# Column layout of the latent RMS-norm statistics in the per-group front of the MLA, memory cross-attention and PEER layer, at two blocks per group

A Trainium2 kernel in raw Bass, reviewed for correctness before it was run.

## The reference

~~~python
import math
import jax, jax.numpy as jnp
from jax import lax
import numpy as np
D_MODEL = 1024
BATCH = 1
SEQ = 1024
DEPTH = 1
MEM_LEN = 256
MLA_HEADS = 8
QK_NOPE_DIM = 64
QK_ROPE_DIM = 32
V_HEAD_DIM = 64
Q_LORA_RANK = 384
KV_LORA_RANK = 256
MLA_OUT = MLA_HEADS * V_HEAD_DIM
CONV_GROUPS = 8
CONV_DIM = 512
CONV_WIDTH = 3
GROUP_DIM = 64
MIX_WIDTH = MLA_OUT + CONV_DIM
IN_PROJ_COLS = Q_LORA_RANK + KV_LORA_RANK + QK_ROPE_DIM + 3 * CONV_DIM
ROPE_THETA = 10000.0
Q_BLOCK = 128
X_HEADS = 4
X_HEAD_DIM = D_MODEL // X_HEADS
PEER_HEADS = 8
PEER_KEYS = 128
PEER_EXPERTS = PEER_KEYS * PEER_KEYS
PEER_QDIM = 128
PEER_TOPK = 16
PEER_BLOCK = 128
EPS = 1e-6
kernel_name = 'hybrid_mla_shortconv_memxattn_peer'
def rmsnorm(t, g):
    tf = t.astype(jnp.float32)
    tf = tf * lax.rsqrt(jnp.mean(tf * tf, axis=-1, keepdims=True) + EPS)
    return (tf * g.astype(jnp.float32)).astype(t.dtype)
def rope_tables(positions, dim, dtype):
    inv = ROPE_THETA ** (-jnp.arange(0, dim, 2, dtype=jnp.float32) / dim)
    ang = positions.astype(jnp.float32)[..., None] * inv
    return jnp.cos(ang).astype(dtype), jnp.sin(ang).astype(dtype)
def apply_rope(t, cos, sin):
    half = t.shape[-1] // 2
    t1, t2 = t[..., :half], t[..., half:]
    return jnp.concatenate([t1 * cos - t2 * sin, t2 * cos + t1 * sin], axis=-1)
def mla_branch(c_q, c_kv, k_rope_raw, cos, sin, g_q, w_uq, g_kv, w_ukv):
    B, S, _ = c_q.shape
    q = (rmsnorm(c_q, g_q) @ w_uq).reshape(B, S, MLA_HEADS, QK_NOPE_DIM + QK_ROPE_DIM)
    q_nope = q[..., :QK_NOPE_DIM]
    q_rope = apply_rope(q[..., QK_NOPE_DIM:], cos[:, :, None, :], sin[:, :, None, :])
    kv = (rmsnorm(c_kv, g_kv) @ w_ukv).reshape(B, S, MLA_HEADS, QK_NOPE_DIM + V_HEAD_DIM)
    k_nope = kv[..., :QK_NOPE_DIM]
    v = kv[..., QK_NOPE_DIM:]
    k_rope = apply_rope(k_rope_raw, cos, sin)
    scale = 1.0 / math.sqrt(QK_NOPE_DIM + QK_ROPE_DIM)
    kpos = jnp.arange(S)
    def block(i):
        start = i * Q_BLOCK
        qn = lax.dynamic_slice_in_dim(q_nope, start, Q_BLOCK, axis=1)
        qr = lax.dynamic_slice_in_dim(q_rope, start, Q_BLOCK, axis=1)
        s = (jnp.einsum('bqhd,bkhd->bhqk', qn, k_nope)
             + jnp.einsum('bqhd,bkd->bhqk', qr, k_rope)).astype(jnp.float32) * scale
        qpos = start + jnp.arange(Q_BLOCK)
        mask = kpos[None, :] <= qpos[:, None]
        s = jnp.where(mask[None, None], s, -jnp.inf)
        p = jax.nn.softmax(s, axis=-1).astype(v.dtype)
        return jnp.einsum('bhqk,bkhd->bqhd', p, v)
    o = lax.map(block, jnp.arange(S // Q_BLOCK))
    return jnp.transpose(o, (1, 0, 2, 3, 4)).reshape(B, S, MLA_OUT)
def short_conv_branch(gate_b, gate_c, hx, conv_w):
    z = gate_c * hx
    zc = lax.conv_general_dilated(
        z, conv_w[:, None, :].astype(z.dtype), window_strides=(1,),
        padding=[(CONV_WIDTH - 1, 0)], dimension_numbers=('NWC', 'WIO', 'NWC'),
        feature_group_count=CONV_DIM)
    return gate_b * zc
def mixer_block(xn, cos, sin, w_in, g_q, w_uq, g_kv, w_ukv, conv_w, g_out, w_o):
    B, S, _ = xn.shape
    proj = xn @ w_in
    o1 = Q_LORA_RANK
    o2 = o1 + KV_LORA_RANK
    o3 = o2 + QK_ROPE_DIM
    o4 = o3 + CONV_DIM
    o5 = o4 + CONV_DIM
    y_mla = mla_branch(proj[..., :o1], proj[..., o1:o2], proj[..., o2:o3],
                       cos, sin, g_q, w_uq, g_kv, w_ukv)
    y_conv = short_conv_branch(proj[..., o3:o4], proj[..., o4:o5], proj[..., o5:], conv_w)
    y = jnp.concatenate([y_mla, y_conv], axis=-1).reshape(B, S, MIX_WIDTH // GROUP_DIM, GROUP_DIM)
    y = rmsnorm(y, g_out.reshape(MIX_WIDTH // GROUP_DIM, GROUP_DIM)).reshape(B, S, MIX_WIDTH)
    return y @ w_o
def memory_xattn(hn, memn, w_xq, w_xkv, w_xo):
    B, S, D = hn.shape
    M = memn.shape[1]
    q = (hn @ w_xq).reshape(B, S, X_HEADS, X_HEAD_DIM)
    kv = (memn @ w_xkv).reshape(B, M, 2, X_HEADS, X_HEAD_DIM)
    k, v = kv[:, :, 0], kv[:, :, 1]
    s = jnp.einsum('bshd,bmhd->bhsm', q, k).astype(jnp.float32) / math.sqrt(X_HEAD_DIM)
    p = jax.nn.softmax(s, axis=-1).astype(v.dtype)
    o = jnp.einsum('bhsm,bmhd->bshd', p, v).reshape(B, S, D)
    return o @ w_xo
def peer_ffn(hn, w_pq, sub_keys, u_experts, v_experts):
    B, S, D = hn.shape
    T = B * S
    xt = hn.reshape(T, D)
    q = (xt @ w_pq).reshape(T, PEER_HEADS, 2, PEER_QDIM // 2)
    s = jnp.einsum('thcd,hcnd->thcn', q, sub_keys).astype(jnp.float32)
    s_top, i_top = lax.top_k(s, PEER_TOPK)
    cand_s = (s_top[:, :, 0, :, None] + s_top[:, :, 1, None, :]).reshape(T, PEER_HEADS, PEER_TOPK * PEER_TOPK)
    cand_i = (i_top[:, :, 0, :, None] * PEER_KEYS + i_top[:, :, 1, None, :]).reshape(T, PEER_HEADS, PEER_TOPK * PEER_TOPK)
    best_s, best_pos = lax.top_k(cand_s, PEER_TOPK)
    experts = jnp.take_along_axis(cand_i, best_pos, axis=-1)
    gates = jax.nn.softmax(best_s, axis=-1).astype(hn.dtype)
    nb = T // PEER_BLOCK
    def block(args):
        xb, eb, gb = args
        u_sel = jnp.take(u_experts, eb, axis=0)
        a = jax.nn.gelu(jnp.einsum('td,thkd->thk', xb, u_sel)) * gb
        v_sel = jnp.take(v_experts, eb, axis=0)
        return jnp.einsum('thk,thkd->td', a, v_sel)
    out = lax.map(block, (xt.reshape(nb, PEER_BLOCK, D),
                          experts.reshape(nb, PEER_BLOCK, PEER_HEADS, PEER_TOPK),
                          gates.reshape(nb, PEER_BLOCK, PEER_HEADS, PEER_TOPK)))
    return out.reshape(B, S, D)
def setup_inputs(seed: int = 0) -> dict:
    key = jax.random.key(seed)
    ks = iter(jax.random.split(key, 32))
    f32 = jnp.float32
    def nrm(shape, scale):
        return jax.random.normal(next(ks), shape, f32) * scale
    def gain(shape):
        return 1.0 + 0.02 * jax.random.normal(next(ks), shape, f32)
    L = DEPTH
    x = jax.random.normal(next(ks), (BATCH, SEQ, D_MODEL), f32)
    mem = jax.random.normal(next(ks), (BATCH, MEM_LEN, D_MODEL), f32)
    offs = jax.random.randint(next(ks), (BATCH, 1), 0, 1024, dtype=jnp.int32)
    positions = offs + jnp.arange(SEQ, dtype=jnp.int32)[None, :]
    return {
        'x': x,
        'mem': mem,
        'positions': positions,
        'g_mix': gain((L, D_MODEL)),
        'w_in': nrm((L, D_MODEL, IN_PROJ_COLS), D_MODEL ** -0.5),
        'g_q': gain((L, Q_LORA_RANK)),
        'w_uq': nrm((L, Q_LORA_RANK, MLA_HEADS * (QK_NOPE_DIM + QK_ROPE_DIM)), Q_LORA_RANK ** -0.5),
        'g_kv': gain((L, KV_LORA_RANK)),
        'w_ukv': nrm((L, KV_LORA_RANK, MLA_HEADS * (QK_NOPE_DIM + V_HEAD_DIM)), KV_LORA_RANK ** -0.5),
        'conv_w': nrm((L, CONV_WIDTH, CONV_DIM), CONV_WIDTH ** -0.5),
        'g_out': gain((L, MIX_WIDTH)),
        'w_o': nrm((L, MIX_WIDTH, D_MODEL), MIX_WIDTH ** -0.5),
        'g_x': gain((L, D_MODEL)),
        'g_mem': gain((L, D_MODEL)),
        'w_xq': nrm((L, D_MODEL, D_MODEL), D_MODEL ** -0.5),
        'w_xkv': nrm((L, D_MODEL, 2 * D_MODEL), D_MODEL ** -0.5),
        'w_xo': nrm((L, D_MODEL, D_MODEL), D_MODEL ** -0.5),
        'g_ffn': gain((L, D_MODEL)),
        'w_pq': nrm((L, D_MODEL, PEER_HEADS * PEER_QDIM), D_MODEL ** -0.5),
        'sub_keys': nrm((L, PEER_HEADS, 2, PEER_KEYS, PEER_QDIM // 2), (PEER_QDIM // 2) ** -0.5),
        'u_experts': nrm((L, PEER_EXPERTS, D_MODEL), D_MODEL ** -0.5),
        'v_experts': nrm((L, PEER_EXPERTS, D_MODEL), PEER_HEADS ** -0.5),
        'g_final': gain((D_MODEL,)),
    }
def reference(x, mem, positions, g_mix, w_in, g_q, w_uq, g_kv, w_ukv, conv_w, g_out, w_o,
              g_x, g_mem, w_xq, w_xkv, w_xo, g_ffn, w_pq, sub_keys, u_experts, v_experts, g_final):
    cos, sin = rope_tables(positions, QK_ROPE_DIM, x.dtype)
    h = x
    for l in range(DEPTH):
        h = h + mixer_block(rmsnorm(h, g_mix[l]), cos, sin, w_in[l], g_q[l], w_uq[l],
                            g_kv[l], w_ukv[l], conv_w[l], g_out[l], w_o[l])
        h = h + memory_xattn(rmsnorm(h, g_x[l]), rmsnorm(mem, g_mem[l]),
                             w_xq[l], w_xkv[l], w_xo[l])
        h = h + peer_ffn(rmsnorm(h, g_ffn[l]), w_pq[l], sub_keys[l], u_experts[l], v_experts[l])
    return rmsnorm(h, g_final)
_drawn_inputs = setup_inputs
def setup_inputs(seed=0):
    import zlib
    import numpy as np
    out = dict(_drawn_inputs(seed))
    spreads = {}
    factors = {'g_q': 3.173, 'g_out': 2.716, 'g_x': 8.0, 'g_mem': 8.0, 'g_ffn': 22.886, 'g_final': 7.96}
    for name, (base, spread) in spreads.items():
        noise = np.random.default_rng([zlib.crc32(name.encode()), seed]).standard_normal(out[name].shape)
        drawn = base * np.exp(spread * noise) if base else spread * noise
        out[name] = __import__('jax').numpy.asarray(drawn.astype(out[name].dtype))
    for name, factor in factors.items():
        out[name] = (out[name] * factor).astype(out[name].dtype)
    return out
~~~

## The kernel before

This version read memory that it had not written, or went out of bounds:

~~~text
RuntimeError: Attempt to read data for sbuf tensor std_65 (id: 22) accessed memory that's partially uninitialized
~~~

Parts that the change does not touch are left out, as marked.

~~~python
import math
from contextlib import ExitStack
import concourse.bass as bass
from concourse import mybir
F32 = mybir.dt.float32
BF16 = mybir.dt.bfloat16
U32 = mybir.dt.uint32
I32 = mybir.dt.int32
ALU = mybir.AluOpType
ACT = mybir.ActivationFunctionType
AX_X = mybir.AxisListType.X
P = 128
SEQ = 1024
D = 1024
KT = D // P
BLOCKS = SEQ // P
MEM = 256
HEADS = 8
NOPE, ROPE, VDIM = 64, 32, 64
HALF = ROPE // 2
QK = NOPE + ROPE
QRANK, KVRANK = 384, 256
QT, KVT = QRANK // P, KVRANK // P
LT = QT + KVT
CONV = 512
TAPS = 3
GROUPS, GDIM = 16, 64
XHEADS, XDIM = 4, 256
PHEADS, PKEYS, PDIM = 8, 128, 64
TOPK = 16
EXPERTS = PHEADS * TOPK
EPS = 1e-6
NEG = -1e30
LOWEST = -3e38
ROUNDER = 1.5 * 2 ** 23
TURN_PARTS = (6.28125, 0.0019350051879882812, 2 * math.pi - 6.28125 - 0.0019350051879882812)
PI_BELOW = 3.1415925
HALFC = 512
HB = 2
NG = BLOCKS // HB
GT = HB * P
HH = HB * HEADS
WRING = 3
WCHUNK = 2048
RING = 6
RECTS = [(0, 1, 16), (1, 1, 8), (2, 2, 5), (4, 4, 3), (8, 8, 1)]
CAND = sum(ni * nj for _, ni, nj in RECTS)
PB = 3
PASSES = 2
DENSE = PB * PASSES
GTOK = 4
SUB = 16
SUBS = PB * P // SUB
BATCHES = P // GTOK
G_JOBS = BATCHES + 1
JA = 3
GROUP = 8
GROUPS_N = PKEYS // GROUP
VRING = 6
URING = 7
RRING = 9
CHUNK = 2
LOAD_AT = 64
ROOM = {"xT": 1, "c": 3, "gc": 5, "hx": 5, "gb": 3, "qk": 6, "head": 2, "wo": 4, "ca": 4, "cb": 4, "pq": 5, "ps": 1}
TOPK_PIECE = 4
FOURTH_AT, FIFTH_AT = 44, 86
POOL_CONSTS = 25
LATENTS = [(0, 2), (2, 1), (3, 2)]
G_MIX, G_Q, G_KV, G_OUT, G_X, G_MEM = 0, KT, KT + QT, KT + QT + KVT, 2 * KT + QT + KVT, 3 * KT + QT + KVT
G_COLS = 4 * KT + QT + KVT
def block_chunks(w):
    return ([(w["w_cq"], c, 4 * QRANK) for c in range(2)]
            + [(w["w_ckvr"], c, 4 * (KVRANK + ROPE)) for c in range(2)]
            + [(w["w_conv"], c, WCHUNK) for c in range(6)]
            + [(w["w_uq"], c, QT * QRANK) for c in range(2)]
# ... lines 76 to 81 left out
C_CQ, C_CKVR, C_CONV, C_UQ, C_UKV, C_O, C_A, C_B, C_PQ, C_KEYS = 0, 2, 4, 10, 12, 13, 17, 21, 25, 29
CHUNKS = 30
FOLDS = [("kv", 0), ("kv", 1), ("a", 0), ("a", 1), ("kv", 2), ("kv", 3), ("b", 0), ("b", 1)]
FOLD_CHUNKS = 2 * len(FOLDS)
# ... lines 86 to 119 left out
JOBS = bank_jobs()
JOB = {(part, stage, i): n for n, (part, stage, i, _) in enumerate(JOBS)}
EMPTIER = [who for *_, who in JOBS]
COUNT = [EMPTIER[:n + 1].count(who) for n, who in enumerate(EMPTIER)]
# ... lines 124 to 137 left out
CHUNK_LAST = chunk_last_jobs()
KB = 1024
FIRST_BYTE = 16512
LAST_BYTE = 229344
def layer_kernel(nc, w, out):
    ctx = ExitStack()
    with ctx:
# ... lines 145 to 148 left out
        def sem(name):
            return ctx.enter_context(nc.semaphore(name))
        def dram(name, shape):
            return nc.dram_tensor(name, shape, F32, kind="Internal").ap()
# ... lines 153 to 179 left out
        ss = const("ss", [P, 16])
        std = const("std", [P, 24])
        rinv = const("rinv", [P, 24])
        oss = const("oss", [P, HB, HEADS])
        nmx = const("nmx", [P, 4])
# ... lines 185 to 209 left out
        T = at("T", 88.75, [P, KT, GT])
# ... lines 211 to 265 left out
        ps = ctx.enter_context(nc.psum_tensor("ps", [P, 8, HALFC], F32))
# ... lines 267 to 278 left out
        bank_set = sem("bank_set")
        act_out = sem("act_out")
        dve_out = sem("dve_out")
        root_set = sem("root_set")
        scaled_set = sem("scaled_set")
        fold_stored = [sem(f"fold_stored{s}") for s in range(2)]
        sq_set = sem("sq_set")
        latr_set = sem("latr_set")
        gsq_set = sem("gsq_set")
        yc_set = sem("yc_set")
# ... lines 289 to 339 left out
        def emptied(eng, part, stage, i):
            n = JOB[part, stage, i]
            eng.wait_ge(act_out if EMPTIER[n] == "A" else dve_out, COUNT[n])
        def chunk_no(g, c):
            return FOLD_CHUNKS + g * CHUNKS + c
# ... lines 345 to 365 left out
        def _(sp):
# ... lines 367 to 381 left out
            def front(g):
# ... lines 383 to 386 left out
                sp.wait_ge(hn_set, (g + 1) * HB)
                both = slice(g * HB, (g + 1) * HB)
                sp.dma_start(hn_park[both].rearrange("b p d -> p b d"), hn[:]).then_inc(hn_parked, 16)
                sp.dma_start(h_park[both].rearrange("b p d -> p b d"), h[:]).then_inc(h_parked, 16)
                if g + 1 < NG:
                    sp.wait_ge(h_parked, 16 * (g + 1))
# ... lines 393 to 510 left out
        def _(act):
            def root(dst, src, width, times=1.0, bias=0):
                return act.activation(dst, src, ACT.Sqrt, bias=eps[:, bias:bias + 1], scale=times / width)
            def folds():
                for n, (kind, part) in enumerate(FOLDS):
                    if kind == "kv":
# ... lines 517 to 519 left out
                        act.copy(dst[:, k0:k0 + 2, :], bank("m", kind, 2 * part).rearrange("p (k m) -> p k m", k=2))\
                            .then_inc(act_out, 1)
                        continue
                    for q in range(2):
# ... lines 524 to 527 left out
                        for k in (0, 2):
                            i = 8 * part + 4 * q + k
                            filled(act, "m", kind, i)
                            gain = gcol[:, G_X + 4 * q + k:G_X + 4 * q + k + 1] if kind == "a" else 1.0
                            act.activation(fold[q][:, k, :], bank("m", kind, i), ACT.Copy, scale=gain).then_inc(act_out, 1)
                        emptied(act, "m", kind, 8 * part + 4 * q + 2)
                        emptied(act, "m", kind, 8 * part + 4 * q + 3)
                        act.dma_start(w["cross_" + kind][c], fold[q][:].rearrange("p k m -> p (k m)"))\
                            .then_inc(fold_stored[q], 16)
            def weights_out(b):
                p, first = b // PB, b * G_JOBS
                act.wait_ge(gate_in, b + 1)
                act.activation(gate[:, b, :], gate[:, b, :], ACT.Exp)
                act.wait_ge(dot_set, (b + 1) * EXPERTS)
                act.activation(dots[:, b % 4, :], dots[:, b % 4, :], ACT.Gelu_apprx_tanh).then_inc(val_in, 1)
                act.wait_ge(g_set, first + 1)
                act.copy(selT[:, b % 2].rearrange("p s t -> p (s t)"), ps[:, 6 + first % 2, 0:3 * P]).then_inc(g_out, 1)
                act.drain()
                yield
                def one_hots(k):
                    m = b * BATCHES + k
                    if m >= JA:
                        pm = m - JA
                        act.wait_ge(g_set, pm // BATCHES * G_JOBS + pm % BATCHES + 2)
                    for t in range(GTOK):
                        tok = k * GTOK + t
                        act.activation(onehot[:, m % JA, 0, t, :], iota[:], ACT.Abs, bias=selT[:, b % 2, 1, tok:tok + 1])
                    act.drain()
                    act.activation(onehot[:, m % JA, 0].rearrange("p t j -> p (t j)"),
                                   onehot[:, m % JA, 0].rearrange("p t j -> p (t j)"), ACT.Relu, bias=ones[:, 0:1],
                                   scale=-1.0).then_inc(j_set, 1)
                def evict(k):
                    n = first + 1 + k
                    sub = b % PB * (P // SUB) + k // (SUB // GTOK)
                    slot = sub % 2
                    t0 = k % (SUB // GTOK) * GTOK
                    if t0 == 0 and p * SUBS + sub >= 2:
                        act.wait_ge(gs_stored[slot], 16 * ((p * SUBS + sub) // 2))
                    act.wait_ge(g_set, n + 1)
                    act.copy(gates_s[:, slot, :, t0:t0 + GTOK, :].rearrange("p n t i -> p t n i"),
                             ps[:, 6 + n % 2, :].rearrange("p (t n i) -> p t n i", t=GTOK, n=GROUPS_N)).then_inc(g_out, 1)
                    if t0 + GTOK == SUB:
                        act.wait_ge(g_out, n + 1)
                        act.dma_start(gd[p, sub], gates_s[:, slot].rearrange("p n t i -> p n (t i)")).then_inc(gs_stored[slot], 16)
                for k in range(BATCHES):
                    one_hots(k)
                    if k:
                        evict(k - 1)
                    yield
                evict(BATCHES - 1)
            def front(g, work):
                act.wait_ge(x_in, 16 * (g + 1))
                for b in range(HB):
                    act.drain()
                    act.activation(junk[:], h[:, b, :], ACT.Square, accum_out=ss[:, b:b + 1])
                act.drain()
                root(std[:, 0:HB], ss[:, 0:HB], D).then_inc(root_set, 1)
                for i, (first, n) in enumerate(LATENTS):
                    filled(act, g, "c", i)
                    two = bank(g, "c", i)[:, 0:n * GT].rearrange("p (m t) -> p m t", m=n)
                    act.activation(sq[:, first:first + n, :], two, ACT.Square).then_inc(sq_set, 1)
                    for m in range(n):
                        ins = act.activation(lat[:, first + m, :], two[:, m, :], ACT.Copy,
                                             scale=gcol[:, G_Q + first + m:G_Q + first + m + 1])
                    ins.then_inc(act_out, 1)
                filled(act, g, "kr", 0)
                act.copy(krs[:].rearrange("p b r -> p (b r)"), bank(g, "kr", 0)[:, 0:HB * ROPE]).then_inc(act_out, 1)
                for i in range(2):
                    filled(act, g, "gc", i)
                    act.copy(gcb[:, 2 * i:2 * i + 2, :].rearrange("p m t -> p (m t)"), bank(g, "gc", i)).then_inc(act_out, 1)
                filled(act, g, "ss", 0)
                both = bank(g, "ss", 0)
                root(std[:, 4:4 + HB], both[:, 0:HB], QRANK, QK, 1)
                root(std[:, 8:8 + HB], both[:, HB:2 * HB], KVRANK).then_inc(act_out, 1)
                for i in range(2):
                    emptied(act, g, "gb", i)
                    act.activation(gsq[:, 2 * i:2 * i + 2, :], T2[:, 4 + 2 * i:6 + 2 * i, :], ACT.Square).then_inc(gsq_set, 1)
                act.wait_ge(latr_set, g + 1)
                for b in range(HB + 1):
                    if b < HB:
                        tile = qk[b % 2]
                        for s in range(2):
                            filled(act, g, "q", 2 * b + s)
                            act.activation(tile[:, 4 * s:4 * s + 4, :],
                                           bank(g, "q", 2 * b + s)[:, 0:QRANK].rearrange("p (h d) -> p h d", h=4),
                                           ACT.Copy, scale=rinv[:, 4 + b:5 + b]).then_inc(act_out, 1)
                        for s in range(2):
                            filled(act, g, "kv", 2 * b + s)
                            kv = bank(g, "kv", 2 * b + s).rearrange("p (h d) -> p h d", h=4)
                            act.activation(tile[:, HEADS + 4 * s:HEADS + 4 * s + 4, 0:NOPE], kv[:, :, 0:NOPE], ACT.Copy,
                                           scale=rinv[:, 8 + b:9 + b])
                            act.activation(vals[:, g * HB + b, s * 4 * VDIM:(s + 1) * 4 * VDIM]
                                           .rearrange("p (h d) -> p h d", h=4), kv[:, :, NOPE:], ACT.Copy,
                                           scale=rinv[:, 8 + b:9 + b]).then_inc(act_out, 1)
                        filled(act, g, "gss", b)
                        root(gsq[:, 2 * b:2 * b + 2, :].rearrange("p m t -> p (m t)"), bank(g, "gss", b), GDIM).then_inc(act_out, 1)
                    if b:
                        for s in range(2):
                            i = 2 * (b - 1) + s
                            filled(act, g, "qT", i)
                            act.copy(qT[:, 4 * s:4 * s + 4, tokens(b - 1)],
                                     bank(g, "qT", i)[0:QK, :].rearrange("p (h t) -> p h t", h=4)).then_inc(act_out, 1)
                        for s in range(2):
                            i = 2 * (b - 1) + s
                            filled(act, g, "kT", i)
                            first = (g * HB + b - 1) * P
                            act.copy(kT[:, 4 * s:4 * s + 4, first:first + P],
                                     bank(g, "kT", i)[0:QK, :].rearrange("p (h t) -> p h t", h=4)).then_inc(act_out, 1)
                def exps(i):
                    n = key_blocks(g, i) * P
                    act.wait_ge(max_set, g * HH + i + 1)
                    act.activation(probs[:, i % 3, 0:n], head_scores(i, n), ACT.Exp, bias=nmx[:, i % 4:i % 4 + 1],
                                   accum_out=rsum[:, i // HEADS, i % HEADS:i % HEADS + 1]).then_inc(prob_set, 1)
                def turned(i):
                    n = key_blocks(g, i) * P
                    m = min(n, HALFC)
                    act.wait_ge(turn0_set, g * HH + i + 1)
                    if i >= 2:
                        act.wait_ge(weigh_set, g * HH + i - 1)
                    act.copy(probT[:, i % 2, 0:m], ps[:, 4 if g >= NG // 2 else 4 + i % 2, 0:m]).then_inc(pt0_set, 1)
                    if n > HALFC:
                        act.wait_ge(turn1_set, (g - NG // 2) * HH + i + 1)
                        act.copy(probT[:, i % 2, HALFC:n], ps[:, 5, 0:n - HALFC]).then_inc(pt1_set, 1)
                def heads_out(b):
                    act.wait_ge(weigh_set, g * HH + 8 * b + 8)
                    act.copy(ot[:, b, :], ps[:, 6 + b % 2, :])
                    act.activation(osq[:, b, :], ps[:, 6 + b % 2, :], ACT.Square).then_inc(o_out, 1)
                for i in range(HH + 4):
                    if i < HH:
                        exps(i)
                    if 2 <= i < HH + 2:
                        turned(i - 2)
                    if i >= 11 and (i - 11) % 8 == 0:
                        heads_out((i - 11) // 8)
                act.wait_ge(oss_set, g + 1)
                act.activation(orin[:], ostd[:], ACT.Sqrt, scale=1.0 / VDIM).then_inc(root_set, 1)
                for i in range(2 * HB):
                    if i >= HB:
                        emptied(act, g, "wo", i)
                        act.drain()
                        act.activation(junk[:], h[:, i - HB, :], ACT.Square, accum_out=ss[:, 4 + i - HB:5 + i - HB])
                    take(work, 2)
                act.drain()
                root(std[:, 12:12 + HB], ss[:, 4:4 + HB], D, XDIM, 2).then_inc(root_set, 1)
                for i in range(2 * HB):
                    filled(act, g, "hT", i)
                    act.copy(T[:, 4 * (i % 2):4 * (i % 2) + 4, tokens(i // 2)],
                             bank(g, "hT", i).rearrange("p (k t) -> p k t", k=4)).then_inc(act_out, 1)
                    take(work, 2)
                for i in range(2 * HB):
                    half, b = i // HB, i % HB
                    act.wait_ge(xmax_set, g * 2 * HB + i + 1)
                    for hh in range(2):
                        hd = 2 * half + hh
                        ins = act.activation(xprobs[:, b, hd * MEM:(hd + 1) * MEM],
                                             bank(g, "ca", i)[:, hh * MEM:(hh + 1) * MEM], ACT.Exp,
                                             bias=xbias[:, b, hd:hd + 1], scale=rinv[:, 12 + b:13 + b],
                                             accum_out=xsum[:, b, hd:hd + 1])
                    ins.then_inc(act_out, 1)
                    take(work, 2)
                for i in range(2 * HB):
                    filled(act, g, "pT", i)
                    act.copy(T2[:, 4 * (i % 2):4 * (i % 2) + 4, tokens(i // 2)],
                             bank(g, "pT", i).rearrange("p (k t) -> p k t", k=4)).then_inc(act_out, 1)
                    take(work, 2)
                for i in range(2 * HB):
# ... lines 694 to 698 left out
                act.drain()
                root(std[:, 16:16 + HB], ss[:, 8:8 + HB], D).then_inc(root_set, 1)
                for i in range(2 * HB):
                    filled(act, g, "nT", i)
                    act.copy(T[:, 4 * (i % 2):4 * (i % 2) + 4, tokens(i // 2)],
                             bank(g, "nT", i).rearrange("p (k t) -> p k t", k=4)).then_inc(act_out, 1)
                    take(work, 2)
                for i in range(4):
                    filled(act, g, "pq", i)
                    act.copy(T2[:, 2 * i:2 * i + 2, :].rearrange("p m t -> p (m t)"), bank(g, "pq", i)).then_inc(act_out, 1)
                    take(work, 2)
                act.wait_ge(hn_parked, 16 * (g + 1))
                for i in range(4 * HB):
                    b, j = i // 4, i % 4
                    filled(act, g, "ps", i)
                    first = (j % 2 * PHEADS + j // 2 * 4) * PKEYS
                    act.copy(scores_s[:, b, first:first + HALFC], bank(g, "ps", i)).then_inc(act_out, 1)
                    take(work, 2)
                rest_of(work)
# ... lines 718 to 720 left out
            def final_roots(p):
# ... lines 722 to 725 left out
                act.drain()
                root(fstd[:, 0:PB], fss[:, 0:PB], D).then_inc(froot_set, 1)
            def store_pass(p):
                act.wait_ge(out_set, p * PB + PB)
# ... lines 730 to 738 left out
            act.drain()
            root(std[:, 20:22], ss[:, 12:14], D).then_inc(root_set, 1)
            folds()
            for g in range(NG):
# ... lines 743 to 750 left out
            for b in range(DENSE, BLOCKS):
# ... lines 752 to 767 left out
                act.drain()
                root(fstd[:, 4 + r:5 + r], fss[:, 4 + r:5 + r], D).then_inc(froot_set, 1)
                act.wait_ge(out_set, b + 1 if b + 1 == BLOCKS else PB + 1)
                act.dma_start(out[b * P:(b + 1) * P, :], acc_r[:]).then_inc(r_stored, 16)
        @block.tensor
        def _(pe):
            def open_bank(part, stage, i):
                n = JOB[part, stage, i]
                if n >= RING:
                    pe.wait_ge(act_out if EMPTIER[n - RING] == "A" else dve_out, COUNT[n - RING])
                return ps[:, n % RING, :]
            def turn(part, stage, i, src, tiles=4, rows=P):
# ... lines 780 to 855 left out
            def front(g, work):
# ... lines 857 to 859 left out
                emptied(pe, g, "xT", 2 * HB - 1)
                lats = [(C_CQ, m * P, QRANK) for m in range(QT)] + [(C_CKVR, m * P, KVRANK + ROPE) for m in range(KVT)]
                for i, (first, n) in enumerate(LATENTS):
                    features(g, "c", i, lats[first:first + n])
                dst = open_bank(g, "kr", 0)
                for b in range(HB):
                    for k in range(KT):
                        first = k % 4 * (KVRANK + ROPE) + KVRANK
                        mm = pe.matmul(dst[:, b * ROPE:(b + 1) * ROPE], T[:, k, tokens(b)],
                                       chunk(chunk_no(g, C_CKVR + k // 4))[:, first:first + ROPE],
# ... lines 870 to 1056 left out
        def _(dve):
# ... lines 1058 to 1137 left out
            def products(b):
                for k in range(EXPERTS):
# ... lines 1140 to 1143 left out
                    dve.tensor_tensor_reduce(out=urows[:, n % URING, :], in0=urows[:, n % URING, :], in1=hnb[:, b % 2, :],
                                             scale=1.0, scalar=0.0, op0=ALU.mult, op1=ALU.add,
                                             accum_out=dots[:, b % 4, k:k + 1]).then_inc(dot_set, 1)
                    yield
# ... lines 1148 to 1158 left out
            def normalise_gates(b):
                g3 = gate[:, b, :].rearrange("p (h k) -> p h k", h=PHEADS)
                dve.tensor_reduce(gsum[:], g3, AX_X, ALU.add)
                dve.drain()
                dve.reciprocal(grin[:], gsum[:])
                dve.drain()
                dve.tensor_tensor(g3, g3, grin[:].unsqueeze(2).to_broadcast([P, PHEADS, TOPK]), ALU.mult)
# ... lines 1166 to 1168 left out
                normalise_gates(b)
                if b:
                    dve.wait_ge(g_set, (b - 1) * G_JOBS + 1)
                dve.tensor_scalar(pair_f[:, 0, :], pair_h[:, b, 0, :], 1.0, None, ALU.mult)
                dve.tensor_scalar(pair_f[:, 1, :], pair_h[:, b, 1, :], -1.0, None, ALU.mult)
                dve.tensor_tensor(dots[:, b % 4, :], dots[:, b % 4, :], gate[:, b, :], ALU.mult)
                dve.drain().then_inc(val_set, 1)
                yield
                for k in range(BATCHES):
                    n = b * BATCHES + k
                    if k == 0:
                        dve.wait_ge(g_out, b * G_JOBS + 1)
                    if n >= JA:
                        m = n - JA
                        dve.wait_ge(g_set, m // BATCHES * G_JOBS + m % BATCHES + 2)
                    for t in range(GTOK):
                        tok = k * GTOK + t
                        ins = dve.tensor_scalar(onehot[:, n % JA, 1, t, :], iota[:], selT[:, b % 2, 0, tok:tok + 1],
                                                selT[:, b % 2, 2, tok:tok + 1], ALU.is_equal, ALU.mult)
                    ins.then_inc(a_set, 1)
                    yield
            def first_two():
                yield from weighted(0)
                yield from weighted(1)
            def folds():
                for n, (kind, part) in enumerate(FOLDS):
                    if kind == "kv":
                        dst = (xkT, xvT)[part // 2]
                        k0 = 4 * (part % 2) + 2
                        filled(dve, "m", kind, 2 * part + 1)
                        dve.tensor_copy(dst[:, k0:k0 + 2, :], bank("m", kind, 2 * part + 1).rearrange("p (k m) -> p k m", k=2))\
                            .then_inc(dve_out, 1)
                        continue
                    for q in range(2):
                        stage = 2 * (part if kind == "a" else 2 + part) + q
                        if stage >= 2:
                            dve.wait_ge(fold_stored[q], 16 * (stage // 2))
                        for k in (1, 3):
                            i = 8 * part + 4 * q + k
                            filled(dve, "m", kind, i)
                            if kind == "a":
                                dve.tensor_scalar(fold[q][:, k, :], bank("m", kind, i),
                                                  gcol[:, G_X + 4 * q + k:G_X + 4 * q + k + 1], None, ALU.mult).then_inc(dve_out, 1)
                            else:
                                dve.tensor_copy(fold[q][:, k, :], bank("m", kind, i)).then_inc(dve_out, 1)
            def gains(first, tiles):
                return gcol[:, first:first + tiles].unsqueeze(2).to_broadcast([P, tiles, P])
            def add_to_h(g, stage, i):
                half, b = i // HB, i % HB
                filled(dve, g, stage, i)
                dve.tensor_tensor(h[:, b, half_cols(half)], h[:, b, half_cols(half)], bank(g, stage, i), ALU.add)\
                    .then_inc(dve_out, 1)
            def front(g, work, made):
                dve.wait_ge(root_set, 1 + g * 4 + 1)
                dve.reciprocal(rinv[:, 0:HB], std[:, 0:HB])
                dve.drain()
                if g:
                    for s in range(HB):
                        dve.wait_ge(scores_out[s], 16 * g)
                for b in range(HB):
                    dve.tensor_scalar(xs[:, b, :], h[:, b, :], rinv[:, b:b + 1], None, ALU.mult).then_inc(scaled_set, 1)
                for i in range(2 * HB):
                    b, q = i // 2, i % 2
                    take(work, ROOM["xT"])
                    filled(dve, g, "xT", i)
                    dve.tensor_tensor(T[:, 4 * q:4 * q + 4, tokens(b)], bank(g, "xT", i).rearrange("p (k t) -> p k t", k=4),
                                      gains(G_MIX + 4 * q, 4), ALU.mult).then_inc(dve_out, 1)
                take(work, 3 * ROOM["c"])
                take(work, ROOM["gc"])
                emptied(dve, g, "ss", 0)
                dve.reciprocal(rinv[:, 4:12], std[:, 4:12]).then_inc(latr_set, 1)
                dve.tensor_copy(z[:, :, 0:2], zt[:])
                for i in range(2):
                    filled(dve, g, "hx", i)
                    emptied(dve, g, "gc", i)
                    dve.tensor_tensor(z[:, 2 * i:2 * i + 2, 2:], gcb[:, 2 * i:2 * i + 2, :],
                                      bank(g, "hx", i).rearrange("p (m t) -> p m t", m=2), ALU.mult).then_inc(dve_out, 1)
                    take(work, ROOM["hx"] if i == 0 else 0)
                dve.drain()
                if g == 0:
                    dve.wait_ge(taps_in, 16 * 3)
                for m in range(4):
                    dve.tensor_scalar(T2[:, 4 + m, :], z[:, m, 0:GT], convw[:, 0, m:m + 1], None, ALU.mult)
                dve.drain()
                for k in (1, 2):
                    for m in range(4):
                        dve.scalar_tensor_tensor(out=T2[:, 4 + m, :], in0=z[:, m, k:k + GT], scalar=convw[:, k, m:m + 1],
                                                 in1=T2[:, 4 + m, :], op0=ALU.mult, op1=ALU.add)
                    dve.drain()
                dve.tensor_copy(zt[:], z[:, :, GT:])
                for i in range(2):
                    take(work, ROOM["gb"])
                    filled(dve, g, "gb", i)
                    dve.tensor_tensor(T2[:, 4 + 2 * i:6 + 2 * i, :], T2[:, 4 + 2 * i:6 + 2 * i, :],
                                      bank(g, "gb", i).rearrange("p (m t) -> p m t", m=2), ALU.mult).then_inc(dve_out, 1)
                for b in range(HB):
                    take(work, ROOM["qk"])
                    tile = qk[b % 2]
                    emptied(dve, g, "kr", 0)
                    dve.tensor_copy(tile[:, HEADS:, NOPE:], krs[:, b, :].unsqueeze(1).to_broadcast([P, HEADS, ROPE]))
                    emptied(dve, g, "kv", 2 * b + 1)
                    dve.drain()
                    t1, t2 = tile[:, :, NOPE:NOPE + HALF], tile[:, :, NOPE + HALF:]
                    cos = cos_t[:, g * HB + b, :].unsqueeze(1).to_broadcast([P, 2 * HEADS, HALF])
                    sin = sin_t[:, g * HB + b, :].unsqueeze(1).to_broadcast([P, 2 * HEADS, HALF])
                    dve.tensor_tensor(rtmp[:, 0], t1, sin, ALU.mult)
                    dve.tensor_tensor(rtmp[:, 1], t2, sin, ALU.mult)
                    dve.drain()
                    dve.tensor_tensor(t1, t1, cos, ALU.mult)
                    dve.tensor_tensor(t2, t2, cos, ALU.mult)
                    dve.drain()
                    dve.tensor_tensor(t1, t1, rtmp[:, 1], ALU.subtract)
                    dve.tensor_tensor(t2, t2, rtmp[:, 0], ALU.add).then_inc(qk_set, 1)
                for b in range(HB):
                    emptied(dve, g, "gss", b)
                    two = gsq[:, 2 * b:2 * b + 2, :].rearrange("p m t -> p (m t)")
                    dve.reciprocal(two, two)
                    dve.drain()
                    for m in range(2 * b, 2 * b + 2):
                        dve.scalar_tensor_tensor(out=T2[:, 4 + m, :], in0=T2[:, 4 + m, :],
                                                 scalar=gcol[:, G_OUT + 4 + m:G_OUT + 5 + m], in1=gsq[:, m, :],
                                                 op0=ALU.mult, op1=ALU.mult).then_inc(yc_set, 1)
                def biggest(i):
                    n = key_blocks(g, i) * P
                    dve.wait_ge(score_set, g * HH + i + 1)
                    dve.tensor_reduce(nmx[:, i % 4:i % 4 + 1], head_scores(i, n), AX_X, ALU.max, negate=True).then_inc(max_set, 1)
                def head_squares(b):
                    dve.wait_ge(o_out, g * HB + b + 1)
                    dve.tensor_reduce(oss[:, b, :], osq[:, b, :].rearrange("p (h d) -> p h d", h=HEADS), AX_X, ALU.add)
                for i in range(HH):
                    biggest(i)
                    take(work, ROOM["head"])
                    if i == 14:
                        head_squares(0)
                head_squares(1)
                dve.tensor_tensor(ostd[:], rsum[:], rsum[:], ALU.mult)
                dve.drain()
                dve.scalar_tensor_tensor(out=ostd[:], in0=ostd[:], scalar=VDIM * EPS, in1=oss[:], op0=ALU.mult, op1=ALU.add)\
                    .then_inc(oss_set, 1)
                dve.wait_ge(root_set, 1 + g * 4 + 2)
                dve.reciprocal(orin[:], orin[:])
                dve.drain()
                for b in range(HB):
# ... lines 1312 to 1325 left out
                dve.wait_ge(root_set, 1 + g * 4 + 3)
                dve.reciprocal(rinv[:, 12:12 + HB], std[:, 12:12 + HB])
                for i in range(2 * HB):
                    take(made, 2)
                def spread(b):
                    emptied(dve, g, "ca", HB + b)
                    dve.reciprocal(xrin[:, b, :], xsum[:, b, :])
                    dve.drain()
                    x4 = xprobs[:, b, :].rearrange("p (h m) -> p h m", h=XHEADS)
                    dve.tensor_tensor(x4, x4, xrin[:, b, :].unsqueeze(2).to_broadcast([P, XHEADS, MEM]), ALU.mult)\
                        .then_inc(xprob_set, 1)
                for i in range(2 * HB):
# ... lines 1338 to 1343 left out
                    dve.tensor_scalar(xbias[:, b, 2 * half:2 * half + 2], xmx[:, b, 2 * half:2 * half + 2],
                                      rinv[:, 12 + b:13 + b], None, ALU.mult).then_inc(xmax_set, 1)
                    take(made, 2)
                    if i > HB:
# ... lines 1348 to 1355 left out
                dve.wait_ge(root_set, 1 + g * 4 + 4)
                dve.reciprocal(rinv[:, 16:16 + HB], std[:, 16:16 + HB])
                dve.drain()
                dve.wait_ge(gffn_in, 16 * (g + 1))
                for b in range(HB):
                    dve.scalar_tensor_tensor(out=hn[:, b, :], in0=h[:, b, :], scalar=rinv[:, 16 + b:17 + b], in1=g_ffn[:],
                                             op0=ALU.mult, op1=ALU.mult).then_inc(hn_set, 1)
                for i in range(2 * HB):
# ... lines 1364 to 1378 left out
            def finish_pass(p):
                dve.wait_ge(froot_set, 1 if p == 0 else 3)
                dve.reciprocal(frin[:, 0:PB], fstd[:, 0:PB])
                dve.drain()
                if p == 0:
# ... lines 1384 to 1387 left out
            def gathered(b):
# ... lines 1389 to 1393 left out
                def product(k):
                    m = r * EXPERTS + k
                    dve.wait_ge(rows_in[m % RRING], 16 * (m // RRING + 1))
                    row = rows[m % RRING]
                    dve.tensor_tensor_reduce(out=row[:, 0:D], in0=row[:, 0:D], in1=hnb[:, b % 2, :], scale=1.0, scalar=0.0,
                                             op0=ALU.mult, op1=ALU.add, accum_out=dots[:, b % 4, k:k + 1]).then_inc(dot_set, 1)
                def add_row(k):
# ... lines 1401 to 1419 left out
            def finish_block(b):
                r = b - DENSE
                dve.wait_ge(froot_set, 2 if r == 0 else 4)
                dve.reciprocal(frin[:, 4 + r:5 + r], fstd[:, 4 + r:5 + r])
                dve.drain()
                dve.scalar_tensor_tensor(out=acc_r[:], in0=acc_r[:], scalar=frin[:, 4 + r:5 + r], in1=g_fin[:],
# ... lines 1426 to 1449 left out
            dve.wait_ge(root_set, 1)
            dve.reciprocal(rinv[:, 20:22], std[:, 20:22])
            dve.drain()
            for m in range(2):
                dve.tensor_scalar(mems[:, m, :], memx[:, m, :], rinv[:, 20 + m:21 + m], None, ALU.mult).then_inc(scaled_set, 1)
            for i in range(4):
                m, q = i // 2, i % 2
# ... lines 1457 to 1495 left out
def kernel(**inputs):
# ... lines 1497 to 1501 left out
    w_in = one["w_in"]
    at = np.cumsum([0, QRANK, KVRANK + ROPE, CONV, CONV, CONV])
    gate_b, gate_c, hx = (w_in[:, at[i]:at[i + 1]] for i in (2, 3, 4))
    arrays = {
# ... lines 1506 to 1511 left out
        "w_cq": _chunks(w_in[:, at[0]:at[1]], 1, QRANK),
        "w_ckvr": _chunks(w_in[:, at[1]:at[2]], 1, KVRANK + ROPE),
        "w_conv": np.concatenate([_chunks(m, 1, CONV) for m in (gate_c, hx, gate_b)]),
        "w_uq": one["w_uq"].reshape(QT, P, 2, QRANK).transpose(2, 1, 0, 3).reshape(2, P, QT * QRANK),
# ... lines 1516 to 1526 left out
    w = {k: nc.dram_tensor("in_" + k, a.shape, mybir.dt.from_np(a.dtype), kind="ExternalInput").ap() for k, a in arrays.items()}
    for name in ("cross_a", "cross_b"):
        w[name] = nc.dram_tensor(name, [4, P, WCHUNK], F32, kind="Internal").ap()
    out = nc.dram_tensor("out", [1, SEQ, D], F32, kind="ExternalOutput").ap()
# ... lines 1531 to 1533 left out
~~~

## The change

The front of the layer handles the sequence in groups of `HB = 2` blocks and keeps small per-token statistics in fixed columns of `std` and `rinv`. The change places the roots for the query latent and the key/value latent side by side, at columns `4:4 + HB` and `4 + HB:4 + 2 * HB`. One reciprocal then covers exactly the written columns. The two ScalarE evictions of the key/value projection take their scale from the moved columns.

~~~diff
--- before.py
+++ after.py
@@ -597,9 +597,9 @@
                     act.copy(gcb[:, 2 * i:2 * i + 2, :].rearrange("p m t -> p (m t)"), bank(g, "gc", i)).then_inc(act_out, 1)
                 filled(act, g, "ss", 0)
                 both = bank(g, "ss", 0)
                 root(std[:, 4:4 + HB], both[:, 0:HB], QRANK, QK, 1)
-                root(std[:, 8:8 + HB], both[:, HB:2 * HB], KVRANK).then_inc(act_out, 1)
+                root(std[:, 4 + HB:4 + 2 * HB], both[:, HB:2 * HB], KVRANK).then_inc(act_out, 1)
                 for i in range(2):
                     emptied(act, g, "gb", i)
                     act.activation(gsq[:, 2 * i:2 * i + 2, :], T2[:, 4 + 2 * i:6 + 2 * i, :], ACT.Square).then_inc(gsq_set, 1)
                 act.wait_ge(latr_set, g + 1)
@@ -614,12 +614,12 @@
                         for s in range(2):
                             filled(act, g, "kv", 2 * b + s)
                             kv = bank(g, "kv", 2 * b + s).rearrange("p (h d) -> p h d", h=4)
                             act.activation(tile[:, HEADS + 4 * s:HEADS + 4 * s + 4, 0:NOPE], kv[:, :, 0:NOPE], ACT.Copy,
-                                           scale=rinv[:, 8 + b:9 + b])
+                                           scale=rinv[:, 4 + HB + b:5 + HB + b])
                             act.activation(vals[:, g * HB + b, s * 4 * VDIM:(s + 1) * 4 * VDIM]
                                            .rearrange("p (h d) -> p h d", h=4), kv[:, :, NOPE:], ACT.Copy,
-                                           scale=rinv[:, 8 + b:9 + b]).then_inc(act_out, 1)
+                                           scale=rinv[:, 4 + HB + b:5 + HB + b]).then_inc(act_out, 1)
                         filled(act, g, "gss", b)
                         root(gsq[:, 2 * b:2 * b + 2, :].rearrange("p m t -> p (m t)"), bank(g, "gss", b), GDIM).then_inc(act_out, 1)
                     if b:
                         for s in range(2):
@@ -1235,9 +1235,9 @@
                                       gains(G_MIX + 4 * q, 4), ALU.mult).then_inc(dve_out, 1)
                 take(work, 3 * ROOM["c"])
                 take(work, ROOM["gc"])
                 emptied(dve, g, "ss", 0)
-                dve.reciprocal(rinv[:, 4:12], std[:, 4:12]).then_inc(latr_set, 1)
+                dve.reciprocal(rinv[:, 4:4 + 2 * HB], std[:, 4:4 + 2 * HB]).then_inc(latr_set, 1)
                 dve.tensor_copy(z[:, :, 0:2], zt[:])
                 for i in range(2):
                     filled(dve, g, "hx", i)
                     emptied(dve, g, "gc", i)
~~~

## The check

The check is the build for the chip, then a run in the instruction-level simulator with its race detector on. The run must end, and the outputs must be finite and agree with the reference within bounds. The ways it can end:

A. it passes
B. a data race: two accesses to the same memory (SBUF, PSUM or DRAM) that nothing orders, a PSUM bank conflict among them
C. a semaphore race: a wait that different increments can meet, or an increment or clear that is not ordered with a wait and can change what the wait sees
D. deadlock or hang: instructions wait on each other for ever, whether the build finds the cycle, the simulator stops, or the run times out
E. NaN or inf turns up in an output or on the way
F. wrong values: finite, but they differ from the reference by more than the check allows
G. a read of memory that was never written or still holds another tile's data, or an access out of bounds
H. the build refuses the kernel: no space, an operand or instruction that the hardware rules do not allow, or a check of the builder such as low-precision accumulation
I. the chip stops the program with an error

## The review, before the run

**The changed columns.** With `HB = 2`, ScalarE writes `std[:, 4:6]` and `std[:, 6:8]`. VectorE reads `std[:, 4:8]` and writes `rinv[:, 4:8]`. The old reciprocal read `4:12` while only 4, 5, 8 and 9 were written, which explains the reported error.

- The q eviction uses `rinv[:, 4 + b:5 + b]`, columns 4 and 5. The kv eviction uses `rinv[:, 4 + HB + b:5 + HB + b]`, columns 6 and 7. Both are right.
- The other users sit at 0:2, 12:14, 16:18 and 20:22. Nothing overlaps, and no visible reader of columns 8 to 11 remains.

**Ordering of these columns.**
- Both roots precede VectorE's `emptied(dve, g, "ss", 0)`, because the second carries the `act_out` increment.
- ScalarE reads `rinv` after `act.wait_ge(latr_set, g + 1)`, one increment per group. That wait also protects `std` from the next group's roots.
- VectorE rewrites `rinv[:, 4:8]` in group g+1 only after `emptied(dve, g, "kv", 2 * b + 1)` in group g.

**Other counts, found safe.**
- `root_set`: one before the loop and four per group, against waits `1 + g * 4 + 1` to `+ 4`.
- `turned`: n exceeds 512 only for g >= 2, matching `(g - NG // 2) * HH + i + 1`.
- `heads_out` fires at i = 11 and 19, which is two blocks. `head_squares(0)` at i = 14 has the scores it needs.
- `probT` reuse waits for `weigh_set` of head i-2. `probs` has three slots, and `turned(i-3)` runs before `exps(i)`.
- `gates_s`: `SUBS = 24` is even, so slot parity and `gs_stored` counts hold across passes.
- Allocation is untouched and the earlier version reached simulation, so a new build refusal is unlikely.

**Numerics.** `ostd = oss + VDIM * EPS * rsum^2`, then a root scaled by 1/VDIM, equals the group norm of the normalised head. The tanh GELU matches the reference's default.

**Least trusted place: the end of the layer.** The run now gets past the first group and reaches the finishing code. The waits there imply this order:
- `finish_pass` waits for `froot_set` 1 or 3, and `finish_block` for 2 or 4. The order is pass 0, block 6, pass 1, block 7.
- ScalarE stores block 6 after `out_set >= PB + 1 = 4`, and block 7 after `out_set >= 8`.
- With one increment per finished block, `out_set` therefore stands at 3, 4, 7 and 8 after the four steps.

`store_pass` waits `act.wait_ge(out_set, p * PB + PB)`. For p = 0 that is 3, which is correct. For p = 1 it is 6, but block 6 has already supplied one increment. Six means only two of the three blocks of pass 1 are normalised; the last needs 7.

A store of that third block may then read the accumulator while VectorE is still writing it. Per the Trainium skill's DMA page, the ordering an author has is a semaphore wait before the dependent transfer is issued. A wait for 6 does not supply it for the seventh write.

The formula fits a schedule of uninterrupted dense passes, not one with a gathered block between them. The wait for 8 comes after every possible call, because nothing follows the final `dma_start` of the loop body. Omitted lines could still close the gap, for instance if `store_pass(1)` follows a wait on later VectorE work.

**Other doubts.**
- `weighted` multiplies by `gate` with only two unrelated VectorE operations after `normalise_gates`. Three lines omitted at the end of that function have room for a drain.
- PSUM banks 6 and 7 are shared by the attention heads and the gate jobs, with the PE side not shown.
- The interleaved `take(work, ...)` schedules across engines could block each other.

Chances: A 0.31, B 0.38, C 0.03, D 0.09, E 0.02, F 0.08, G 0.06, H 0.02, I 0.01.

Forecast: B

## The result

The version failed with a data race.

~~~text
RaceCondition: Single-core race (core 0)
WRITE(kT_84) without proper synchronization with prior op READ(fold0_86) that updates fold_stored0 to 64, but this WRITE only waited on fold_stored0 >= 48. The prior op is SDMA packets on HWDGE queue of Activation (qActDynamicHW) engines 0,1,2,3,4,5,6,7,8,9,10,11,12,13,14,15 (#6 on engine 0).
Prior Instruction I-5332 : ACT DMACopy wait:S[dve_out]>=22 out=[dt.float32@cross_b_set+262144:[[2048, 128], [1, 2048]]] in=[dt.float32@fold0_86_set:[[2048, 128], [1, 2048]]] queue=qActDynamicHW mode=Copy oob_is_err=True cce_op=AluOpType.bypass single_packet=False ant_dge_precooked=True  update:S[fold_stored0]+=16
Current Instruction I-5402 : ACT TensorCopy wait:S[bank_set]>=72 out=[dt.float32@kT_84_set:[[8192, 96], [1024, 4], [1, 128]]] in=[dt.float32@ps_set+2560:[[4096, 96], [1, 512]]]  update:S[act_out]++1
~~~

## The repair

A later version passed the same check. Against the failing version:

~~~diff
--- before.py
+++ after.py
@@ -597,18 +597,21 @@
                     act.copy(gcb[:, 2 * i:2 * i + 2, :].rearrange("p m t -> p (m t)"), bank(g, "gc", i)).then_inc(act_out, 1)
                 filled(act, g, "ss", 0)
                 both = bank(g, "ss", 0)
                 root(std[:, 4:4 + HB], both[:, 0:HB], QRANK, QK, 1)
                 root(std[:, 4 + HB:4 + 2 * HB], both[:, HB:2 * HB], KVRANK).then_inc(act_out, 1)
                 for i in range(2):
                     emptied(act, g, "gb", i)
                     act.activation(gsq[:, 2 * i:2 * i + 2, :], T2[:, 4 + 2 * i:6 + 2 * i, :], ACT.Square).then_inc(gsq_set, 1)
                 act.wait_ge(latr_set, g + 1)
+                if g == 0:
+                    for s in range(2):
+                        act.wait_ge(fold_stored[s], 16 * 4)
                 for b in range(HB + 1):
                     if b < HB:
                         tile = qk[b % 2]
                         for s in range(2):
                             filled(act, g, "q", 2 * b + s)
                             act.activation(tile[:, 4 * s:4 * s + 4, :],
                                            bank(g, "q", 2 * b + s)[:, 0:QRANK].rearrange("p (h d) -> p h d", h=4),
                                            ACT.Copy, scale=rinv[:, 4 + b:5 + b]).then_inc(act_out, 1)
                         for s in range(2):
@@ -720,19 +723,19 @@
                 yield from weights_out(1)
             def final_roots(p):
                 act.wait_ge(sums_out, p + 1)
                 for b in range(PB):
                     act.drain()
                     act.activation(junk[:], acc_s[:, b, :], ACT.Square, accum_out=fss[:, b:b + 1])
                 act.drain()
                 root(fstd[:, 0:PB], fss[:, 0:PB], D).then_inc(froot_set, 1)
             def store_pass(p):
-                act.wait_ge(out_set, p * PB + PB)
+                act.wait_ge(out_set, PB if p == 0 else 2 * PB + 1)
                 act.dma_start(out[p * PB * P:(p + 1) * PB * P, :].rearrange("(b p) d -> p b d", p=P), acc_s[:]).then_inc(s_stored, 16)
             act.wait_ge(dve_set, 1)
             act.wait_ge(angle_set, 1)
             act.activation(sin_t[:], ang[:, 2], ACT.Sin)
             act.activation(cos_t[:], ang[:, 3], ACT.Sin).then_inc(sincos_set, 1)
             act.wait_ge(mem_in, 16)
             for m in range(2):
                 act.drain()
                 act.activation(junk[:], memx[:, m, :], ACT.Square, accum_out=ss[:, 12 + m:13 + m])
~~~

## Which parts matter

Each of these was run through the same check:

- only the part of the repair at lines 606 to 606 (from `for b in range(HB + 1):`) of the failing version: failed with a data race ("RaceCondition: Single-core race (core 0) / READ(acc_s_101) without proper synchronization with prior op WRITE(acc_s_101) which is DVE instruction #4812, but this READ is only synchronized with DVE instructions through #4811. The current op is SDMA packets on HWDGE queue of Activation (qActDynamicHW) engines 0,1,2,3,4,5,6,7,8,9,10,11,12,13,14,15 (#61 on engine 0). / Prior Instruction I-22005 : DVE TensorScalarPtr out=[dt.float32@acc_s_101_set+2048:[[3072, 128], [1, 1024]]] in=[dt.float32@acc_s_101_set+2048:[[3072, 128], [1, 1024]], dt.float32@frin_80_set+")
- only the part of the repair at lines 729 to 729 (from `act.wait_ge(out_set, p * PB + PB)`) of the failing version: failed with a data race, as before

## Why

The run stops on an overlay between a staging buffer of the weight folding and the key buffer of the attention. The message pairs `WRITE(kT_84)` with `READ(fold0_86)`, so the two tensors share bytes. The placement lines are left out.

**The first race.** In ScalarE's `folds()`, each staged chunk is stored by `act.dma_start(w["cross_" + kind][c], fold[q][:]...)` with `.then_inc(fold_stored[q], 16)`. `FOLDS` has two "a" parts and two "b" parts, so each of the two buffers is stored four times. `fold_stored0` therefore ends at 64.

The shown reuse wait is VectorE's `dve.wait_ge(fold_stored[q], 16 * (stage // 2))`. Its last use for buffer 0 is the "b", part 1 fold with stage 2 * (2 + 1) + 0 = 6, which gives 48. That wait covers the first three stores. The message names the fourth: it updates `fold_stored0 to 64`.

The write is the `act.copy(kT[...])` in `front`. Its output has no offset in `kT`, so it is head half s = 0 and `first` = 0: group 0, block 0. ScalarE issued the store earlier itself, but issuing a transfer does not wait for it. The copy waits only for `bank_set>=72`, which says that PSUM is filled. By the tool's account, no wait on its path carries more than 48.

**The second race.** `store_pass` waits `act.wait_ge(out_set, p * PB + PB)`, which is 6 for p = 1. Block 6 has already added one, so the third block of that pass needs 7.

With only the `fold_stored` wait added, the run failed on `acc_s_101`. VectorE's write at offset 2048 in a row of 3072, which is the third of three 1024-wide blocks, was not ordered before a read by a transfer on ScalarE's queue. The wait for p = 0 keeps its value in the repair, so the store at fault is that of p = 1.

**The repair.** Both parts are needed.
- The wait `act.wait_ge(fold_stored[s], 16 * 4)` for both buffers at g = 0 removes the first race, because all four reads of each buffer end before any write that ScalarE makes in the loop. Later groups follow in ScalarE's program order. It cannot hang on itself, since `folds()` issues those stores before the groups.
- The wait `PB if p == 0 else 2 * PB + 1` removes the second race. Alone it failed "as before".
- Each part adds the missing ordering, so these are cures and not a silencing of the check.

**The reviewed change.** The `std` and `rinv` columns have nothing to do with either race. Columns 6 and 7 were never written in the earlier version, so its reciprocal of `4:12` stops at group 0. The `kT` copy comes after `act.wait_ge(latr_set, g + 1)`, which needs that reciprocal. The earlier version could not reach this point, and the change uncovered the race.

**Not settled.** The evidence does not show whether `fold[1]` also lies under a buffer written in that loop. The repair waits for both buffers, and a wait on buffer 0 only was not run.

## On a chip

Both races can do harm on a chip: a late fourth store could put key values into `cross_b` in place of folded weights, and the pass-1 store could write out a third block that is not yet normalised. This rests on the code and on the Trainium skill's page "DMA: Bandwidth & Descriptors", by which only the full completion count shows that a transfer has finished. How often either window would be hit is not shown.

## The review in hindsight

The letter was right, and the race it named is real. The step "Six means only two of the three blocks of pass 1 are normalised; the last needs 7" was confirmed by the run with only the `fold_stored` part of the repair, down to the third block.

It was not the first failure. The review wrote "The run now gets past the first group and reaches the finishing code." That was assumed: nowhere did the review look at `fold_stored` or at what else occupies the fold buffers.

The shown code held half of the evidence. Each fold buffer is stored four times, to 64, while the shown reuse wait `16 * (stage // 2)` reaches 48 at most. No shown line of ScalarE's `front` waits for the last store. `at("T", 88.75, [P, KT, GT])` also shows placement by hand, so overlays were possible. The addresses of `kT` and `fold` are in left-out lines, so the overlap itself could only be suspected.

## What to carry to other kernels

When buffers are placed by hand, count the last transfer out of each staging buffer. Waits for reuse inside the staging loop do not cover the last store, and when that store is on an HWDGE queue, as here, a compute instruction that next writes those bytes needs a wait that covers that store, even on the engine that issued the transfer. When a shared counter is advanced by interleaved kinds of work, derive each wait from the real order of increments. A change that removes an early stop exposes code that never ran, so review that code from the old stopping point onward.
